# A change to a kernel

A Trainium2 kernel in raw Bass. Each change is traced through the code before it is run; then its result is given, and at the end why.

## The inputs

From the reference program:

~~~python
D_MODEL = 1024
BATCH = 1
SEQ = 256
DEPTH = 2
CHUNK = 64
N_A = DEPTH // 2
N_B = DEPTH - N_A
N_DENSE = (DEPTH + 1) // 2
N_MOE = DEPTH // 2
GMLP_CHUNK = 128
A_FFN = 6 * D_MODEL
A_HALF = A_FFN // 2
A_GROUPS = 8
A_GROUP_DIM = A_HALF // A_GROUPS
B_HEAD_DIM = 64
B_HEADS = D_MODEL // B_HEAD_DIM
Q_BLOCK = 128
D_FF = ((8 * D_MODEL // 3 + 255) // 256) * 256
N_EXPERTS = 8
TOP_K = 2
D_EXPERT = 7 * D_MODEL // 2
RMS_EPS = 1e-6
NEG_INF = -1e30
HEAD_DIM = 64
ROT_DIM = HEAD_DIM // 4
ROPE_THETA = 500000.0
DIL_GROUPS = ((128, 1), (512, 4), (2048, 16))
HEADS_PER_DIL_GROUP = 2
N_HEADS_A = len(DIL_GROUPS) * HEADS_PER_DIL_GROUP
N_HEADS_B = 6
N_HEADS_M = 4
MOBA_BLOCK = 256
MOBA_TOPK = 3
MOBA_Q_CHUNK = 32
N_MEM = 256
D_FF_2 = 4 * D_MODEL
N_BRANCH = 3
WIDTH_A = N_HEADS_A * HEAD_DIM
WIDTH_A_OUT = HEADS_PER_DIL_GROUP * HEAD_DIM
WIDTH_B = N_HEADS_B * HEAD_DIM
WIDTH_M = N_HEADS_M * HEAD_DIM
D_IN = 3 * WIDTH_A + 3 * WIDTH_B + WIDTH_M + N_BRANCH * D_MODEL
def setup_inputs(seed=0):
    out = dict(first_inputs(seed))
    for name, value in second_inputs(seed + 1).items():
        if name != "x":
            out[name + "_2"] = value
    return out
def setup_inputs(seed=0):
    import zlib
    import numpy as np
    out = dict(_drawn_inputs(seed))
    spreads = {}
    factors = {'a_v_norm_g': 3.173,
     'kv_norm_g': 8.0,
     'kv_b_f': 3.658,
     'k_norm_g': 3.925,
     'b_norm_g': 4.478,
     'q_norm_g': 8.0,
     'norm_mix_2': 3.945,
     'norm_mem_2': 8.0}
    for name, (base, spread) in spreads.items():
        noise = np.random.default_rng([zlib.crc32(name.encode()), seed]).standard_normal(out[name].shape)
        drawn = base * np.exp(spread * noise) if base else spread * noise
        out[name] = jnp.asarray(drawn.astype(out[name].dtype))
    for name, factor in factors.items():
        out[name] = (out[name] * factor).astype(out[name].dtype)
    return out
~~~

## The kernel

This version passes the check below. Parts that the changes do not touch are left out, as marked.

~~~python
from contextlib import ExitStack
import concourse.bass as bass
from concourse import mybir
F32 = mybir.dt.float32
F32R = mybir.dt.float32r
BF16 = mybir.dt.bfloat16
I32 = mybir.dt.int32
U32 = mybir.dt.uint32
ALU = mybir.AluOpType
ACT = mybir.ActivationFunctionType
AX = mybir.AxisListType
P = 128
S = 256
NT = S // P
D = 1024
KC = D // P
BANK = 512
# ... lines 18 to 24 left out
D_FF = 2816
NF = D_FF // 256
# ... lines 27 to 30 left out
SLOTS = P
D_FF2 = 4096
NU = D_FF2 // BANK
W_A, W_B, W_M = 384, 384, 256
# ... lines 35 to 38 left out
UNIT = 2048
RING = 3
AHEAD = RING - 1
E_RAW = 7
C_ID, C_TRI, C_IOTA, C_ONES, C_COS = 0, 128, 256, 384, 640
# ... lines 44 to 46 left out
G_A, G_F, G_KV, G_B, G_BT = 0, 8, 16, 24, 32
G_M = 40
G_K, G_Q, G_BF, G_L = 48, 49, 50, 51
N_SML = G_L + DEPTH * 3 * KC
GATES = [0, 1, 4, 5, 2, 3]
QKVG = [("kv", 0), ("kv", 1), ("bi", 0), ("bi", 1), ("kv", 2), ("kv", 3), ("bi", 2), ("bi", 3)]
# ... lines 53 to 79 left out
FIRST, LAYER = unit_numbers()
N_FIRST, N_LAYER = len(FIRST), len(LAYER)
UNITS = {k: n for n, k in enumerate(FIRST)}
# ... lines 83 to 99 left out
T_NUM, T_BANK, T_PREV = {}, {}, {}
def number_fills():
    last = [None, None]
    for where, keys in (("first", T_FIRST), ("layer", T_LAYER)):
        if where == "layer":
            last = [None, None]
        for n, k in enumerate(keys):
            bank = k[-1] % 2
# ... lines 108 to 168 left out
def program(nc, x, mem, cst_d, masks_d, sml_d, gv_d, gm_d, gfin_d, a_w_in, a_w_spatial, a_w_out, f_w_in, f_w_out, kv_w,
# ... lines 170 to 172 left out
    with ctx:
        def sb(name, shape, dt=F32):
            return ctx.enter_context(nc.sbuf_tensor(name, shape, dt))
        def sem(name):
            return ctx.enter_context(nc.semaphore(name))
        raw = sb("raw", [P, RING, UNIT])
        w_hi = sb("w_hi", [P, RING, UNIT], F32R)
        w_lo = sb("w_lo", [P, RING, UNIT], F32R)
        h = sb("h", [P, NT, D])
        xr = sb("xr", [P, NT, D])
        x_hi = sb("x_hi", [P, KC, S], F32R)
        x_lo = sb("x_lo", [P, KC, S], F32R)
        t_hi = sb("t_hi", [P, KC, S], F32R)
        t_lo = sb("t_lo", [P, KC, S], F32R)
# ... lines 187 to 193 left out
        gcur = sb("gcur", [P, 3 * KC])
# ... lines 195 to 209 left out
        ident = cst[:, C_ID:C_ID + P]
# ... lines 211 to 258 left out
        U = ctx.enter_context(nc.psum_tensor("U", [P, 2, BANK], F32))
        T = ctx.enter_context(nc.psum_tensor("T", [P, 2, BANK], F32))
# ... lines 261 to 264 left out
        def pair(n):
            return [U[:, t, :] for t in range(NT)] if n % 2 == 0 else [Y[:, t, :] for t in range(NT)]
# ... lines 267 to 283 left out
        lo_ready = sem("lo_ready")
        unit_used = sem("unit_used")
        t_filled = sem("t_filled")
        t_split = sem("t_split")
        t_done = sem("t_done")
# ... lines 289 to 344 left out
        def used(key, l=None):
            n = UNITS[key] + 1
            return n if l is None else l * N_LAYER + n
        def filled(key, l=None):
            n = T_NUM[key] + 1
            return n if l is None else l * N_TL + n
        def split(key, l=None):
            n = H_NUM[key] + 1
            return n if l is None else l * N_HL + n
        def proj(key, l=None):
            n = PROJ[key] + 1
            return n if l is None else l * N_PL + n
        def hid(key, l=None):
            n = HID[key] + 1
            return n if l is None else l * NU + n
        def norm_no(key, l=None):
            n = NORMS[key] + 1
            return n if l is None else l * 3 + n
        def xr_no(key, l=None):
            n = XRS[key] + 1
            return n if l is None else l * 3 + n
        def rs_no(key, l=None):
# ... lines 367 to 370 left out
        def sums_no(key, l=None):
# ... lines 372 to 377 left out
        def unit_slot(u):
            return u % RING
# ... lines 380 to 383 left out
        def _(sp):
# ... lines 385 to 413 left out
            for u, key in enumerate(FIRST):
                if u >= RING:
                    sp.wait_ge(lo_ready, u + 1 - RING)
                if key[0] == "fu":
                    both = raw[:, unit_slot(u), :].rearrange("p (kc ab n) -> p ab kc n", kc=4, ab=2)
                    for ab in range(2):
                        sp.dma_start(both[:, ab], f_in[key[1], key[2], ab]).then_inc(loaded[unit_slot(u)], 16)
                    continue
                source = first_src[key[0]](*key[1:])
                sp.dma_start(dst(u, source), source).then_inc(loaded[unit_slot(u)], 16)
# ... lines 424 to 428 left out
            with sp.Fori(0, npass) as ps:
                with sp.Fori(0, N_EXP) as e:
                    base = sp.snap((ps * N_EXP + e) * N_EU)
                    for k, key in enumerate(EXPERT):
                        if k == E_RAW - RING:
                            sp.wait_ge(lo_ready, N_FIRST)
# ... lines 435 to 445 left out
            with sp.Fori(0, DEPTH) as l:
                sp.wait_ge(e_lo, units)
                for key in LAYER:
# ... lines 449 to 452 left out
                    sp.wait_ge(lo_ready, l * N_LAYER + (u + 1 - RING))
                    source = layer_src[key[0]](l, *key[1:])
                    sp.dma_start(dst(u, source), source).then_inc(loaded[unit_slot(u)], 16)
            sp.wait_ge(xr_ready, xr_no("M") + DEPTH * 3 + 1)
            sp.dma_start(out.rearrange("b (t p) d -> p (b t) d", p=P), xr[:, :, :]).then_inc(s_out, 16)
# ... lines 458 to 471 left out
        def _(act):
            at = [0]
            def hi(u, l=None):
# ... lines 475 to 477 left out
                if u >= RING:
                    n = u + 1 - RING
                    act.wait_ge(unit_used, n if l is None else l * N_LAYER + n)
                act.activation(w_hi[:, s, :], raw[:, s, :], ACT.Copy).then_inc(hi_ready, 1)
# ... lines 482 to 491 left out
            def split_rows(name, dest, gain, l=None, groups=4, start=0):
                for g in range(start, groups):
                    act.wait_ge(t_filled, filled((name, g), l))
                    b = T_BANK[name, g]
                    if gain is None:
                        last = act.activation(dest[:, 2 * g:2 * g + 2, :].rearrange("p k n -> p (k n)"), T[:, b, :], ACT.Copy)
                    else:
                        for i in range(2):
                            kc = 2 * g + i
                            last = act.activation(dest[:, kc, :], T[:, b, i * S:(i + 1) * S], ACT.Copy,
                                                  scale=gain[:, kc:kc + 1])
                    last.then_inc(t_split, 1)
            def gains(c):
                return sml[:, c:c + KC]
            def evac(key, dest, func, banks, norm, l=None):
                ahead((*key, 1), l)
                act.wait_ge(unit_used, used((*key, 1), l))
# ... lines 509 to 511 left out
            def hidden(key, func, norm, l=None, width=BANK):
                ahead((*key, 0 if key[1] == 0 else 1), l)
                act.wait_ge(unit_used, used((*key, 1), l))
# ... lines 515 to 520 left out
            def split_hidden(key, chunks, buf, after, l=None):
                ahead(after, l)
                for b in range(chunks // 2):
                    k = (*key, b) if chunks == 4 else key
                    act.wait_ge(t_filled, filled(k, l))
# ... lines 526 to 544 left out
            def pT_copy(i, l):
                act.wait_ge(p_turned, item_no(i, l))
                act.activation(pT_sb[:, 0:BANK], U[:, 0, :], ACT.Copy).then_inc(pT_a, 1)
# ... lines 548 to 557 left out
            for c in range(NA):
                hidden(("au", c), ACT.Gelu, "A")
                if c == 0:
                    for j in range(1, NT * A_GROUPS, 2):
                        t, g = j // A_GROUPS, j % A_GROUPS
                        act.wait_ge(t_filled, filled(("sp", j)))
# ... lines 564 to 608 left out
            act.wait_ge(unit_used, N_FIRST)
# ... lines 610 to 619 left out
            with act.Fori(0, npass) as ps:
                g0 = act.snap(ps * (2 * (N_EXP + 1)))
                with act.Fori(0, N_EXP) as e:
# ... lines 623 to 628 left out
                    def e_hi_next():
# ... lines 630 to 633 left out
                        act.activation(w_hi[:, s, :], e_raw(k), ACT.Copy).then_inc(e_hi, 1)
# ... lines 635 to 644 left out
                    for s in range(NS):
                        e_ahead(EU["up", s, 3])
                        act.wait_ge(e_used, base + (EU["up", s, 3] + 1 + RING))
                        if s >= 1:
                            act.wait_ge(e_hid, step0 + s)
                        act.activation(gu[:, 0, :], U[:, 0, :], ACT.Silu).then_inc(e_silu, 1)
# ... lines 651 to 661 left out
            with act.Fori(0, DEPTH) as l:
# ... lines 663 to 679 left out
                def ahead_gate(b):
                    key, hf = gate_unit(b)
# ... lines 682 to 694 left out
                split_rows("yT", x_hi, None, l)
                ahead(("wo", 3), l)
                split_rows("nU", x_hi, gcur[:, 2 * KC:3 * KC], l)
                root("U", NT, l)
                for c in range(NU):
                    hidden(("mu", c), ACT.Relu, "U", l)
                    split_hidden(("mu", c), 4, c % 2, ("mu", 0, 1) if c == 0 else ("md", c - 1, 1), l)
                ahead(("md", NU - 1, 1), l)
# ... lines 703 to 705 left out
        def _(dve):
            at = [0]
# ... lines 708 to 712 left out
            def lo(u, l=None):
                s = unit_slot(u)
                dve.wait_ge(hi_ready, u + 1 if l is None else l * N_LAYER + (u + 1))
                dve.tensor_tensor(w_lo[:, s, :], raw[:, s, :], w_hi[:, s, :].bitcast(F32), ALU.subtract).then_inc(lo_ready, 1)
            def ahead(key, l=None):
                end = N_FIRST if l is None else N_FIRST + N_LAYER
# ... lines 719 to 730 stand in the diff
                refine(NT, rsn[:, LATE[key], :]).then_inc(rs_ready, 1)
            def inverse(n, key, l=None):
                dve.wait_ge(n_sd, norm_no(key, l))
                order(refine(n, rs[:, 0:n]))
            def refine(n, dest):
# ... lines 736 to 740 left out
            def split_rows(name, hi_d, lo_d, gain, l=None, groups=4, start=0):
                for g in range(start, groups):
                    dve.wait_ge(t_split, split((name, g), l))
                    b = T_BANK[name, g]
                    if gain is None:
                        sl = slice(2 * g, 2 * g + 2)
                        last = dve.tensor_tensor(lo_d[:, sl, :].rearrange("p k n -> p (k n)"), T[:, b, :],
                                                 hi_d[:, sl, :].rearrange("p k n -> p (k n)").bitcast(F32), ALU.subtract)
                    else:
                        for i in range(2):
                            kc = 2 * g + i
                            last = dve.scalar_tensor_tensor(lo_d[:, kc, :], T[:, b, i * S:(i + 1) * S], gain[:, kc:kc + 1],
                                                            hi_d[:, kc, :].bitcast(F32), ALU.mult, ALU.subtract)
                    last.then_inc(t_done, 1)
            def gains(c):
                return sml[:, c:c + KC]
# ... lines 757 to 763 left out
            def split_hidden(key, chunks, buf, after, l=None):
                ahead(after, l)
                for b in range(chunks // 2):
# ... lines 767 to 769 left out
                    dve.tensor_tensor(t_lo[:, sl, :].rearrange("p k n -> p (k n)"), T[:, T_BANK[k], :],
                                      t_hi[:, sl, :].rearrange("p k n -> p (k n)").bitcast(F32),
                                      ALU.subtract).then_inc(t_done, 1)
            def add_residual(key, l=None):
# ... lines 774 to 776 left out
                dve.wait_ge(unit_used, used(key, l))
# ... lines 778 to 785 left out
            def softmax(items, beside, finish, l=None):
                for i in range(-1, len(items)):
                    if i >= 0:
                        n = sum(len(o[1]) for o in items[i][1]) * P
                        dve.wait_ge(p_turned, item_no(i, l))
                        dve.tensor_copy(pT_sb[:, BANK:n], U[:, 1, 0:n - BANK]).then_inc(pT_v, 1)
# ... lines 792 to 802 left out
            def over_sums(t, n):
                order(dve.reciprocal(rsum[:, t, 0:n], sums[:, t, 0:n]))
                return dve.tensor_tensor(xr[:, t, 0:n * HD].rearrange("p (o d) -> p o d", d=HD),
                                         o_bank[:, 0:n * HD].rearrange("p (o d) -> p o d", d=HD),
                                         rsum[:, t, 0:n].unsqueeze(2).to_broadcast([P, n, HD]), ALU.mult)
            dve.wait_ge(s_const, 32)
            dve.wait_ge(s_x, 16)
# ... lines 810 to 818 stand in the diff
            dve.wait_ge(s_bf, 2)
            for c in range(NA):
                ahead(("av", c, 1))
                if c == 1:
                    for i in range(2):
                        dve.wait_ge(t_filled, filled(("wsT", i)))
                        dve.tensor_copy(wsT[:, 4 * i:4 * i + 4, :].rearrange("p g n -> p (g n)"),
                                        T[:, T_BANK["wsT", i], :]).then_inc(t_done, 1)
                    dve.wait_ge(t_done, filled(("wsT", 1)))
                    dve.memset(wsT[HD:P, :, 0:HD], 0.0)
                dve.wait_ge(proj_out, proj(("av", c)))
                for t in range(NT):
                    vs = v_a[:, t, c * BANK:(c + 1) * BANK]
# ... lines 832 to 836 left out
                for t in range(NT):
                    vs = v_a[:, t, c * BANK:(c + 1) * BANK]
                    last = dve.tensor_tensor(vs, vs, gv_b[:, c * BANK:(c + 1) * BANK], ALU.mult)
# ... lines 840 to 845 left out
            for j in range(0, NT * A_GROUPS, 2):
                t, g = j // A_GROUPS, j % A_GROUPS
                dve.wait_ge(t_filled, filled(("sp", j)))
                dve.tensor_scalar(v_a[:, t, g * A_GD:(g + 1) * A_GD], T[:, T_BANK["sp", j], 0:A_GD],
                                  sml[:, G_BT + g:G_BT + g + 1], None, ALU.add).then_inc(sp_v, 1)
            dve.wait_ge(sp_v, A_GROUPS * NT // 2)
            dve.wait_ge(sp_a, A_GROUPS * NT // 2)
            dve.sem_inc(t_done, NT * A_GROUPS)
            for c in range(NA):
                gated(("au", c), lambda t: v_a[:, t, c * BANK:(c + 1) * BANK])
# ... lines 856 to 863 stand in the diff
                dve.wait_ge(hid_act, hid(("fu", c)))
                for t in range(NT):
                    last = dve.scalar_tensor_tensor(pr[:, t, 0:256], U[:, t, 256:512], late("F", t), gu[:, t, 0:256],
                                                    ALU.mult, ALU.mult)
                last.then_inc(hid_ready, 1)
                split_hidden(("fu", c), 2, c % 2, ("fu", 0, 1) if c == 0 else ("fd", c - 1))
            add_residual(("fd", NF - 1))
            dve.wait_ge(s_wr, 16)
            order(dve.tensor_copy(wr2[:, :, 0:N_EXP], wr[:, :, :]))
# ... lines 873 to 880 stand in the diff
            last.then_inc(f_diag, 1)
            dve.tensor_copy(sel, ident[:, 0:HEADS].unsqueeze(2).to_broadcast([P, HEADS, P]))
            def head_norm(rows, key, after):
                for t in range(NT):
                    order(dve.tensor_tensor(sq_t[:, t, :], rows[:, t, :], rows[:, t, :], ALU.mult))
# ... lines 886 to 891 left out
                for t in range(NT):
                    r3 = rows[:, t, :].rearrange("p (o d) -> p o d", d=HD)
# ... lines 894 to 896 left out
            ahead(("kv", 0, 1))
            split_rows("nB", t_hi, t_lo, gains(G_B))
            ahead(("kv", 1, 1))
            dve.wait_ge(proj_out, proj(("kv", 1)))
# ... lines 901 to 903 left out
            head_norm(q_t, "Q", ("kv", 2, 0))
            order(dve.memset(sq_t[:, :, :], 0.0))
            dve.wait_ge(t_filled, filled(("fT", 0)))
            order(dve.tensor_copy(fe[0:HEADS, :], T[0:HEADS, 0, S:2 * S]))
            dve.tensor_tensor(fz[0:HEADS, :], T[0:HEADS, 0, 0:S], fe[0:HEADS, :], ALU.mult).then_inc(t_done, 1)
            dve.wait_ge(t_done, filled(("fT", 0)))
# ... lines 910 to 915 left out
            for g in range(4):
                dve.wait_ge(t_filled, filled(("kT", g)))
                dve.tensor_scalar(kT[:, 2 * g:2 * g + 2, :].rearrange("p k n -> p (k n)"), T[:, T_BANK["kT", g], :],
                                  sml[:, G_K:G_K + 1], None, ALU.mult).then_inc(t_done, 1)
# ... lines 920 to 924 left out
            for g in range(4):
                dve.wait_ge(t_filled, filled(("qT", g)))
# ... lines 927 to 931 left out
                last.then_inc(t_done, 1)
            ahead(("kv", 3, 1))
            def output_gate(t):
                dve.tensor_tensor(xr[:, t, :], xr[:, t, :], gate_t[:, t, :], ALU.mult).then_inc(xr_ready, 1)
# ... lines 936 to 1004 left out
            def gather_lo(b, n):
                dve.wait_ge(e_ghi, n)
                dve.tensor_tensor(x_lo[:, 4 * b:4 * b + 4, 0:SLOTS], Y[:, 3 - b, :].rearrange("p (k n) -> p k n", k=4),
                                  x_hi[:, 4 * b:4 * b + 4, 0:SLOTS].bitcast(F32), ALU.subtract).then_inc(e_glo, 1)
            def put_back(j, n, banks):
                dve.wait_ge(e_scat, n)
                hs = h[:, j // 2, j % 2 * BANK:(j % 2 + 1) * BANK]
                dve.tensor_tensor(hs, hs, banks[j], ALU.add).then_inc(e_add, 1)
            in_loop = [Y[:, 2, :], Y[:, 3, :], Y[:, 2, :], Y[:, 3, :]]
            with dve.Fori(0, npass) as ps:
                dispatch(0)
                with dve.Fori(0, N_EXP) as e:
# ... lines 1017 to 1021 left out
                    def e_lo_next():
# ... lines 1023 to 1025 left out
                        dve.tensor_tensor(w_lo[:, s, :], e_raw(k), w_hi[:, s, :].bitcast(F32), ALU.subtract).then_inc(e_lo, 1)
# ... lines 1027 to 1034 left out
                    for s in range(NS):
                        e_ahead(EU["up", s, 3])
                        dve.wait_ge(e_silu, step0 + (s + 1))
                        dve.tensor_tensor(pr[:, 0, :], gu[:, 0, :], U[:, 1, :], ALU.mult).then_inc(e_hid, 1)
# ... lines 1039 to 1041 left out
                        sl = slice(4 * (s % 2), 4 * (s % 2) + 4)
                        dve.tensor_tensor(t_lo[:, sl, 0:SLOTS], T[:, s % 2, :].rearrange("p (k n) -> p k n", k=4),
                                          t_hi[:, sl, 0:SLOTS].bitcast(F32), ALU.subtract).then_inc(e_tlo, 1)
# ... lines 1045 to 1047 left out
                        if s == 2:
                            dve.wait_ge(e_turn, n + 1)
                            dve.tensor_copy(comb, Y[:, 2, 0:S]).then_inc(e_comb, 1)
# ... lines 1051 to 1055 left out
            with dve.Fori(0, DEPTH) as l:
                at[0] = N_FIRST
                steps[0], steps[1] = 0, dve.snap(l * V_STEPS_LAYER + first_steps)
                dve.tensor_copy(gcur[:, :], sml[:, bass.ds(l * (3 * KC) + G_L, 3 * KC)]).then_inc(g_cur, 1)
                dve.wait_ge(e_scat, npass * (N_EXP * E_SCAT) + E_SCAT)
                dve.wait_ge(y_tile, l * 2 + sums_no("bo"))
                add_tile(0)
                dve.wait_ge(unit_used, l * N_LAYER + N_FIRST)
                add_tile(1).then_inc(h_done, 1)
                lo(N_FIRST, l)
# ... lines 1066 to 1072 stand in the diff
                split_rows("nMem", t_hi, t_lo, gcur[:, KC:2 * KC], l)
                dve.wait_ge(s_mem, l * 16 + 16)
                row_scale(memr, "Mem", l)
                ahead(("mk", 0, 1), l)
                dve.wait_ge(proj_out, proj(("in", NQ - 1), l))
# ... lines 1078 to 1092 left out
                def ahead_gate(b):
                    key, hf = gate_unit(b)
                    ahead((*key, hf), l)
                ahead_gate(0)
                for g in range(4):
                    dve.wait_ge(t_filled, filled(("qT2", g), l))
# ... lines 1099 to 1103 left out
                    last.then_inc(t_done, 1)
                ahead_gate(1)
                for g in range(4):
                    dve.wait_ge(t_filled, filled(("kT2", g), l))
                    dve.tensor_copy(kT[:, 2 * g:2 * g + 2, :].rearrange("p k n -> p (k n)"),
                                    T[:, T_BANK["kT2", g], :]).then_inc(t_done, 1)
# ... lines 1110 to 1116 left out
                def gate_branch(br, t, src):
                    for n in range(2):
                        gs = gat[:, t, br * D + n * BANK:br * D + (n + 1) * BANK]
                        last = dve.tensor_tensor(gs, gs, src(t, n), ALU.mult)
                    return last
                sums_Y = lambda t, n: Y[:, 2 * t + n, :]
                sums_UT = lambda t, n: (U, T)[t][:, n, :]
                ahead(("pj", 0), l)
                dve.wait_ge(proj_out, proj(("in", NQ + GATES[-1]), l))
                dve.wait_ge(unit_used, used(("pj", 0), l))
# ... lines 1127 to 1134 left out
                for t in range(NT):
                    last = dve.tensor_tensor(xr[:, t, :], gat[:, t, 0:D], gat[:, t, 2 * D:3 * D], ALU.add)
                order(last)
                for t in range(NT):
                    if t == 0:
                        dve.wait_ge(pj_sums, l * 2 + 2)
                    else:
                        dve.wait_ge(unit_used, used(("pj", 2), l))
                    gate_branch(1, t, sums_Y).then_inc(branch, 1)
# ... lines 1144 to 1155 stand in the diff
                ahead(("md", NU - 1, 1), l)
                assert steps[0] == V_STEPS_LAYER, steps
            steps[0], steps[1] = first_steps + DEPTH * V_STEPS_LAYER, None
            dve.wait_ge(y_tile, DEPTH * 2 + sums_no("bo"))
            add_tile(0)
            dve.wait_ge(unit_used, N_FIRST + DEPTH * N_LAYER)
            add_tile(1).then_inc(h_done, 1)
            after_h(DEPTH * 2 + 4)
            for t in range(NT):
                last = dve.scalar_tensor_tensor(xr[:, t, :], h[:, t, :], 1.0, h[:, t, :], ALU.mult, ALU.mult,
# ... lines 1166 to 1171 left out
            for t in range(NT):
                last = dve.scalar_tensor_tensor(xr[:, t, :], h[:, t, :], rs[:, t:t + 1], gfin, ALU.mult, ALU.mult)
            last.then_inc(xr_ready, 1)
        @block.tensor
        def _(pe):
            def products(acc, a_hi, a_lo, b_hi, b_lo, first, last):
# ... lines 1178 to 1186 stand in the diff
                last.then_inc(unit_used, 1)
            def up_tile(key, hf, t, banks, a_hi, a_lo):
                s = unit_slot(UNITS[(*key, hf)])
                for q in range(4):
                    kc = 4 * hf + q
                    w = slice(q * BANK, (q + 1) * BANK)
                    tok = slice(t * P, (t + 1) * P)
# ... lines 1194 to 1202 stand in the diff
                up_unit(key, hf, side, a_hi, a_lo, l)
            def beside_half(key, hf, t, a_hi, a_lo, l=None):
                if t == 0:
                    if hf == 0:
                        pe.wait_ge(proj_out, proj(key, l) - 1)
                    pe.wait_ge(lo_ready, used((*key, hf), l))
                last = up_tile(key, hf, t, side, a_hi, a_lo)
                if t == NT - 1:
                    last.then_inc(unit_used, 1)
            def down(key, a_hi, a_lo, first, final, l=None, banks=None):
                u = UNITS[key]
                s = unit_slot(u)
                pe.wait_ge(lo_ready, used(key, l))
                for t in range(NT):
                    for q in range(2):
                        for n in range(2):
                            w = slice(q * D + n * BANK, q * D + (n + 1) * BANK)
                            tok = slice(t * P, (t + 1) * P)
                            last = products(Y[:, 2 * t + n, :], a_hi[:, q, tok], a_lo[:, q, tok], w_hi[:, s, w], w_lo[:, s, w],
                                            first and q == 0, final and q == 1)
                    if final and t == 0:
                        last.then_inc(y_tile, 1)
                last.then_inc(unit_used, 1)
            def fill(key, l=None):
                prev = T_PREV[key]
                if prev is not None:
                    pe.wait_ge(t_done, filled(prev, l))
# ... lines 1230 to 1241 stand in the diff
                    k = (*key, b) if chunks == 4 else key
                    bank = fill(k, l)
                    for i in range(2):
                        for t in range(NT):
# ... lines 1246 to 1256 stand in the diff
                    for i in units:
                        sl = slice(4 * (c % 2) + 2 * i, 4 * (c % 2) + 2 * i + 2)
                        key = (dname, c, i) if per == 2 else (dname, c)
                        down(key, t_hi[:, sl, :], t_lo[:, sl, :], c == 0 and i == 0, c == n_chunks - 1 and i == per - 1, l)
# ... lines 1261 to 1267 stand in the diff
                        downs(c - 1, range(0, 1))
                    turn_hidden((name, c), chunks, l)
                    if c >= 1:
                        downs(c - 1, range(1, per))
                downs(n_chunks - 1, range(per))
            def spatial():
                for j in range(NT * A_GROUPS):
                    t, g = j // A_GROUPS, j % A_GROUPS
                    pe.wait_ge(v_ready, t + 1)
                    if j < 2:
                        bank = fill(("sp", j))
                    else:
                        pe.wait_ge((sp_v, sp_a)[j % 2], j // 2)
                        bank = T[:, T_BANK["sp", j], :]
                    pe.matmul(bank[:, 0:A_GD], wsr[:, t, g, :], v_a[:, t, g * A_GD:(g + 1) * A_GD], start=True, stop=True)\
                        .then_inc(t_filled, 1)
            def softmax(items, value, beside, l=None):
                def logits(i):
# ... lines 1286 to 1288 left out
                    for o, tiles in items[i][1]:
                        for head, kp, kt, v, mask, forget in tiles:
                            dst = logit_bank[:, c:c + P]
                            q = qz[:, head, items[i][0] * P:(items[i][0] + 1) * P]
                            keys = slice(kt * P, (kt + 1) * P)
# ... lines 1294 to 1302 left out
                for i in range(len(items)):
# ... lines 1304 to 1306 left out
                    for j in range(n):
                        last = pe.transpose(U[:, j // 4, j % 4 * P:(j % 4 + 1) * P], p_sb[:, j * P:(j + 1) * P], ident)
# ... lines 1309 to 1317 left out
                    for o, tiles in outs:
                        for m, tile in enumerate(tiles):
                            last = pe.matmul(o_bank[:, o * HD:(o + 1) * HD], pT_sb[:, j * P:(j + 1) * P], value(tile),
                                             start=m == 0, stop=m == len(tiles) - 1)
                            j += 1
# ... lines 1323 to 1332 stand in the diff
                        for q in range(4):
                            last = pe.transpose(bank[:, q * P:(q + 1) * P], ws[:, 4 * i + q, :], ident)
                        last.then_inc(t_filled, 1)
# ... lines 1336 to 1347 stand in the diff
            bank = fill(("fT", 0))
            for n, part in enumerate((x_hi, x_lo)):
                for kc in range(KC):
                    last = pe.matmul(bank[0:HEADS, 0:S], wf[:, kc, :], part[:, kc, :].bitcast(F32),
                                     start=n == 0 and kc == 0, stop=n == 1 and kc == KC - 1)
            pe.wait_ge(f_diag, 1)
            for t in range(NT):
                last = pe.matmul(bank[0:HEADS, S + t * P:S + (t + 1) * P], ones[:, 0:HEADS], diag[:, t, :], start=True, stop=True)
            last.then_inc(t_filled, 1)
            def turn_heads(name, rows):
                for g in range(4):
                    bank = fill((name, g))
                    for i in range(2):
                        for t in range(NT):
                            c = (2 * g + i) * P
                            last = pe.transpose(bank[:, i * S + t * P:i * S + (t + 1) * P], rows[:, t, c:c + P], ident)
                    last.then_inc(t_filled, 1)
            for hf in range(2):
                beside_unit(("kv", 2), hf, True, x_hi, x_lo)
            pe.wait_ge(v_ready, NT + 1)
            turn_heads("kT", k_t)
            beside_unit(("kv", 3), 0, False, x_hi, x_lo)
            pe.wait_ge(v_ready, NT + 2)
            turn_heads("qT", q_t)
            beside_unit(("kv", 3), 1, False, x_hi, x_lo)
            pe.wait_ge(t_done, filled(("qT", 3)))
            pe.wait_ge(proj_out, proj(("bi", 1)))
            pe.wait_ge(ncum_ready, 1)
            pe.wait_ge(s_bf, 2)
            def beside1(i):
                for n in BESIDE1[i + 1]:
                    u, t = n // NT, n % NT
# ... lines 1380 to 1389 stand in the diff
            pe.wait_ge(r_wr, 1)
            for t in range(NT):
                for n, part in enumerate((x_hi, x_lo)):
                    for kc in range(KC):
                        last = pe.matmul(U[:, t, 0:2 * N_EXP], part[:, kc, t * P:(t + 1) * P], wr2[:, kc, :],
                                         start=n == 0 and kc == 0, stop=n == 1 and kc == KC - 1)
            last.then_inc(r_logits, 1)
            pe.wait_ge(r_chosen, 1)
            pe.matmul(U[:, 0, 16:16 + N_EXP], tri, chosen[:, 0, :], start=True, stop=True)
            pe.matmul(U[:, 1, 16:16 + N_EXP], ones, chosen[:, 0, :], start=True, stop=False)
            pe.matmul(U[:, 1, 16:16 + N_EXP], tri, chosen[:, 1, :], start=False, stop=True)
            pe.matmul(U[:, 0, 32:32 + N_EXP], ones, chosen[:, 0, :], start=True, stop=False)
            pe.matmul(U[:, 0, 32:32 + N_EXP], ones, chosen[:, 1, :], start=False, stop=True).then_inc(r_place, 1)
            pe.wait_ge(xr_ready, xr_no("M"))
            def gather(b, disp_no):
                pe.wait_ge(e_disp, disp_no)
                for q in range(4):
                    kc = 4 * b + q
                    for t in range(NT):
                        last = pe.matmul(Y[:, 3 - b, q * SLOTS:(q + 1) * SLOTS], xr[:, t, kc * P:(kc + 1) * P], disp[:, t, :],
                                         start=t == 0, stop=t == NT - 1)
                last.then_inc(e_gath, 1)
            def put_back(j, bank):
                t, n = j // 2, j % 2
                pe.matmul(bank, comb[:, t * P:(t + 1) * P], ye[:, n * BANK:(n + 1) * BANK],
                          start=True, stop=True).then_inc(e_scat, 1)
            npass = pe.alloc_register("npass")
            with pe.Fori(0, npass) as ps:
# ... lines 1418 to 1420 left out
                with pe.Fori(0, N_EXP) as e:
# ... lines 1422 to 1426 left out
                    tok = slice(0, SLOTS)
# ... lines 1428 to 1454 left out
                    for s in range(NS):
# ... lines 1456 to 1466 left out
                        if s == 2:
                            pe.wait_ge(e_add, scat0 + 4)
                            for t in range(NT):
                                last = pe.transpose(Y[:, 2, t * P:(t + 1) * P], dispg[:, t, :], ident)
# ... lines 1471 to 1476 left out
                        for q in range(4):
                            last = pe.transpose(T[:, s % 2, q * P:(q + 1) * P], pr[:, 0, q * P:(q + 1) * P], ident)
# ... lines 1479 to 1484 left out
            passes = pe.value_load(npass_i[0:1, 0:1], min_val=1, max_val=2)
            pe.wait_ge(e_y, passes * N_EXP + 1)
            pe.wait_ge(e_comb, passes * N_EXP + 1)
            pe.wait_ge(e_glo, passes * (2 * N_EXP))
            for j in range(E_SCAT):
# ... lines 1490 to 1498 stand in the diff
                pe.wait_ge(t_done, filled(("nMem", 3), l))
                project(("mk", 0), NQ, t_hi, t_lo, l)
                def gates(b):
                    key, hf = gate_unit(b)
                    beside_unit(key, hf, b == 0, x_hi, x_lo, l)
                def gates_half(n):
                    key, hf = gate_unit(n // NT)
                    beside_half(key, hf, n % NT, x_hi, x_lo, l)
# ... lines 1507 to 1515 left out
                for name, cols in (("qT2", q_at), ("kT2", k_at)):
                    for g in range(4):
                        bank = fill((name, g), l)
                        for i in range(2):
                            rows, c = cols[2 * g + i]
                            for t in range(NT):
                                last = pe.transpose(bank[:, i * S + t * P:i * S + (t + 1) * P], rows[:, t, c:c + P], ident)
                        last.then_inc(t_filled, 1)
                    gates(1 if name == "qT2" else 2)
                pe.wait_ge(t_done, filled(("kT2", 3), l))
                def value(tile):
                    which, head = tile[3]
                    rows, c = {"a": (qkv, a0 + 2 * W_A), "b": (qkv, b0 + 2 * W_B), "m": (km, W_M)}[which]
# ... lines 1529 to 1535 left out
                pe.wait_ge(t_done, filled(("oT2", 2), l))
                def branch_part(kc, t):
                    u, q = ("pj", kc // 2), kc % 2
                    s = unit_slot(UNITS[u])
                    tok = slice(t * P, (t + 1) * P)
                    for n in range(2):
                        w = slice(q * D + n * BANK, q * D + (n + 1) * BANK)
                        acc = (U, T)[t][:, n, :] if kc in (1, 2) else Y[:, 2 * t + n, :]
                        last = products(acc, t_hi[:, kc, tok], t_lo[:, kc, tok], w_hi[:, s, w], w_lo[:, s, w],
                                        kc in (0, 1, 3), kc in (0, 2, 5))
                    return last
                pe.wait_ge(lo_ready, used(("pj", 0), l))
# ... lines 1548 to 1552 left out
                last.then_inc(unit_used, 1)
                pe.wait_ge(lo_ready, used(("pj", 1), l))
                for kc, signal in ((2, pj_sums), (3, unit_used)):
                    if kc == 3:
                        pe.wait_ge(branch, l * 4 + 1)
                    for t in range(NT):
                        last = branch_part(kc, t)
                    last.then_inc(signal, 1)
                pe.wait_ge(lo_ready, used(("pj", 2), l))
                for t, signal in ((0, pj_sums), (1, unit_used)):
                    for kc in (4, 5):
# ... lines 1564 to 1576 stand in the diff
    c = np.zeros((P, N_CST), np.float32)
    c[:, C_ID:C_ID + P] = np.eye(P)
    c[:, C_TRI:C_TRI + P] = q < k
    c[:, C_IOTA:C_IOTA + P] = k
    c[:, C_ONES:C_ONES + S] = 1.0
    allowed = [q >= k, k >= q, (q >= k) & ((q - k) % 4 == 0), (q - k) % 4 == 0,
# ... lines 1583 to 1585 left out
    angle = np.arange(S, dtype=np.float32)[:, None] * inv_freq[None, :]
# ... lines 1587 to 1592 left out
def kernel(**inputs):
# ... lines 1594 to 1599 left out
    for at, name in ((G_A, "a_norm_g"), (G_F, "f_norm_g"), (G_KV, "kv_norm_g"), (G_B, "b_norm_g"), (G_M, "m_norm_g")):
        sml[:, at:at + KC] = a[name].reshape(KC, P).T
# ... lines 1602 to 1605 left out
    for l in range(DEPTH):
        for j, name in enumerate(("norm_mix_2", "norm_mem_2", "norm_mlp_2")):
            at = G_L + (l * 3 + j) * KC
# ... lines 1609 to 1622 left out
~~~

## The check

Each version is built for the chip and then run in the instruction-level simulator with its race detector on. The run must end, and the outputs must be finite and agree with the reference within bounds. A version can fail by a data race, a semaphore race, a deadlock, NaN or inf, wrong values, a read of memory that it has not written, or a refusal by the build. The simulator fills memory that was never written with NaN and refuses most reads of bytes that still belong to an earlier tile.

## Change 1, to the kernel above

~~~diff
--- before.py
+++ after.py
@@ -719,12 +719,14 @@
                 while at[0] < min(UNITS[key] + AHEAD + 1, end):
                     lo(at[0], l)
                     at[0] += 1
-            def row_scale(src, key, l=None):
+            def row_scale(src, key, l=None, between=None):
                 for t in range(NT):
                     last = dve.scalar_tensor_tensor(xr[:, t, :], src[:, t, :], 1.0, src[:, t, :], ALU.mult, ALU.mult,
                                                     accum_out=ss[:, t:t + 1])
                 order(last)
                 dve.tensor_scalar(var[:, 0:NT], ss[:, 0:NT], 1.0 / D, EPS, ALU.mult, ALU.add).then_inc(n_var, 1)
+                if between:
+                    between()
                 if key not in LATE:
                     return inverse(NT, key, l)
                 dve.wait_ge(n_sd, norm_no(key, l))
@@ -810,9 +812,8 @@
             split_rows("nA", x_hi, x_lo, gains(G_A), groups=2)
             lo(0)
             at[0] = 1
-            split_rows("nA", x_hi, x_lo, gains(G_A), start=2)
+            row_scale(h, "A", between=lambda: split_rows("nA", x_hi, x_lo, gains(G_A), start=2))
             ahead(("av", 0, 0))
-            row_scale(h, "A")
             dve.wait_ge(s_mask, 16)
             dve.tensor_copy(identb[:, :], ident).then_inc(s_bf, 1)
             dve.tensor_copy(maskb[:, :, :].rearrange("p m n -> p (m n)"), mask_f).then_inc(s_bf, 1)
@@ -856,8 +857,8 @@
                 split_hidden(("au", c), 4, c % 2, ("au", 0, 1) if c == 0 else ("ad", c - 1, 1))
             add_residual(("ad", NA - 1, 1))
             after_h(1)
-            split_rows("nF", x_hi, x_lo, gains(G_F))
-            row_scale(h, "F")
+            split_rows("nF", x_hi, x_lo, gains(G_F), groups=2)
+            row_scale(h, "F", between=lambda: split_rows("nF", x_hi, x_lo, gains(G_F), start=2))
             dve.wait_ge(rs_ready, rs_no("F"))
             for c in range(NF):
                 ahead(("fu", c, 0 if c == 0 else 1))
@@ -873,8 +874,8 @@
             dve.tensor_tensor(wr2[:, :, N_EXP:2 * N_EXP], wr[:, :, :], wr2[:, :, 0:N_EXP].bitcast(F32),
                               ALU.subtract).then_inc(r_wr, 1)
             after_h(2)
-            split_rows("nKV", x_hi, x_lo, gains(G_KV))
-            row_scale(h, "KV")
+            split_rows("nKV", x_hi, x_lo, gains(G_KV), groups=2)
+            row_scale(h, "KV", between=lambda: split_rows("nKV", x_hi, x_lo, gains(G_KV), start=2))
             dve.wait_ge(rs_ready, rs_no("KV"))
             for t in range(NT):
                 last = dve.tensor_scalar(diag[:, t, :], ident, late("KV", t), None, ALU.mult)
@@ -1066,7 +1067,10 @@
                 at[0] += 1
                 after_h(l * 2 + 4)
                 dve.wait_ge(g_cur, l + 1)
-                split_rows("nX", x_hi, x_lo, gcur[:, 0:KC], l)
+                split_rows("nX", x_hi, x_lo, gcur[:, 0:KC], l, groups=2)
+                lo(N_FIRST + 1, l)
+                at[0] += 1
+                split_rows("nX", x_hi, x_lo, gcur[:, 0:KC], l, start=2)
                 ahead(("in", 0, 0), l)
                 row_scale(h, "X", l)
                 ahead(("in", 1, 1), l)
@@ -1144,12 +1148,13 @@
                     dve.wait_ge(branch, l * 4 + 3 + t)
                     dve.tensor_tensor(xr[:, t, :], xr[:, t, :], gat[:, t, D:2 * D], ALU.add).then_inc(xr_ready, 1)
                 ahead(("pj", 1), l)
-                split_rows("yT", x_hi, x_lo, None, l)
+                split_rows("yT", x_hi, x_lo, None, l, groups=2)
                 ahead(("pj", 2), l)
+                split_rows("yT", x_hi, x_lo, None, l, start=2)
                 add_residual(("wo", 3), l)
                 after_h(l * 2 + 5)
-                split_rows("nU", x_hi, x_lo, gcur[:, 2 * KC:3 * KC], l)
-                row_scale(h, "U", l)
+                split_rows("nU", x_hi, x_lo, gcur[:, 2 * KC:3 * KC], l, groups=2)
+                row_scale(h, "U", l, between=lambda: split_rows("nU", x_hi, x_lo, gcur[:, 2 * KC:3 * KC], l, start=2))
                 for c in range(NU):
                     gated(("mu", c), lambda t: gu[:, t, :], l)
                     split_hidden(("mu", c), 4, c % 2, ("mu", 0, 1) if c == 0 else ("md", c - 1, 1), l)
@@ -1178,9 +1183,7 @@
                 pe.matmul(acc, a_hi, b_hi, start=first, stop=False)
                 pe.matmul(acc, a_lo, b_hi, start=False, stop=False)
                 return pe.matmul(acc, a_hi, b_lo, start=False, stop=last)
-            def up_unit(key, hf, banks, a_hi, a_lo, l=None, fresh=None):
-                if fresh:
-                    pe.wait_ge(t_done, filled((fresh, 2 * hf + 1), l))
+            def up_unit(key, hf, banks, a_hi, a_lo, l=None):
                 pe.wait_ge(lo_ready, used((*key, hf), l))
                 for t in range(NT):
                     last = up_tile(key, hf, t, banks, a_hi, a_lo)
@@ -1194,9 +1197,35 @@
                     last = products(banks[t], a_hi[:, kc, tok], a_lo[:, kc, tok], w_hi[:, s, w], w_lo[:, s, w],
                                     kc == 0, kc == KC - 1)
                 return last
-            def up(key, banks, a_hi, a_lo, l=None, fresh=None):
+            def up(key, banks, a_hi, a_lo, l=None):
                 for hf in range(2):
-                    up_unit(key, hf, banks, a_hi, a_lo, l, fresh)
+                    up_unit(key, hf, banks, a_hi, a_lo, l)
+            def turn_and_up(name, key, banks, l=None):
+                turn_group(name, h, 0, l)
+                turn_group(name, h, 1, l)
+                for hf in range(2):
+                    s = unit_slot(UNITS[(*key, hf)])
+                    pe.wait_ge(lo_ready, used((*key, hf), l))
+                    for g in (2 * hf, 2 * hf + 1):
+                        pe.wait_ge(t_done, filled((name, g), l))
+                        for kc in (2 * g, 2 * g + 1):
+                            w = slice(kc % 4 * BANK, (kc % 4 + 1) * BANK)
+                            for t in range(NT):
+                                tok = slice(t * P, (t + 1) * P)
+                                last = products(banks[t], x_hi[:, kc, tok], x_lo[:, kc, tok], w_hi[:, s, w], w_lo[:, s, w],
+                                                kc == 0, kc == KC - 1)
+                        if g % 2 == 1:
+                            last.then_inc(unit_used, 1)
+                        if hf == 0:
+                            turn_group(name, h, g + 2, l)
+            def turn_and_down(name, dname, l=None):
+                turn_group(name, xr, 0, l)
+                turn_group(name, xr, 1, l)
+                for i in range(4):
+                    pe.wait_ge(t_done, filled((name, i), l))
+                    down((dname, i), x_hi[:, 2 * i:2 * i + 2, :], x_lo[:, 2 * i:2 * i + 2, :], i == 0, i == 3, l)
+                    if i < 2:
+                        turn_group(name, xr, i + 2, l)
             def beside_unit(key, hf, first, a_hi, a_lo, l=None):
                 if hf == 0 and not first:
                     pe.wait_ge(proj_out, proj(key, l) - 1)
@@ -1230,12 +1259,14 @@
                 return T[:, T_BANK[key], :]
             def turn_rows(name, rows, l=None, groups=4):
                 for g in range(groups):
-                    bank = fill((name, g), l)
-                    for i in range(2):
-                        for t in range(NT):
-                            c = (2 * g + i) * P
-                            last = pe.transpose(bank[:, i * S + t * P:i * S + (t + 1) * P], rows[:, t, c:c + P], ident)
-                    last.then_inc(t_filled, 1)
+                    turn_group(name, rows, g, l)
+            def turn_group(name, rows, g, l=None):
+                bank = fill((name, g), l)
+                for i in range(2):
+                    for t in range(NT):
+                        c = (2 * g + i) * P
+                        last = pe.transpose(bank[:, i * S + t * P:i * S + (t + 1) * P], rows[:, t, c:c + P], ident)
+                last.then_inc(t_filled, 1)
             def turn_hidden(key, chunks, l=None):
                 pe.wait_ge(hid_ready, hid(key, l))
                 for b in range(chunks // 2):
@@ -1246,11 +1277,11 @@
                             c = (2 * b + i) * P
                             last = pe.transpose(bank[:, i * S + t * P:i * S + (t + 1) * P], pr[:, t, c:c + P], ident)
                     last.then_inc(t_filled, 1)
-            def project(key, n, a_hi, a_lo, l=None, fresh=None):
+            def project(key, n, a_hi, a_lo, l=None):
                 if n >= 2:
                     pe.wait_ge(proj_out, proj(key, l) - 2)
-                up(key, pair(n), a_hi, a_lo, l, fresh)
-            def mlp(name, dname, n_chunks, chunks, per, l=None, fresh=None):
+                up(key, pair(n), a_hi, a_lo, l)
+            def mlp(name, dname, n_chunks, chunks, per, l=None, norm=None):
                 def downs(c, units):
                     last_fill = (name, c, chunks // 2 - 1) if chunks == 4 else (name, c)
                     pe.wait_ge(t_done, filled(last_fill, l))
@@ -1261,7 +1292,10 @@
                 for c in range(n_chunks):
                     if c >= 1:
                         pe.wait_ge(hid_ready, hid((name, c - 1), l))
-                    up((name, c), pair(0), x_hi, x_lo, l, fresh if c == 0 else None)
+                    if c == 0 and norm:
+                        turn_and_up(norm, (name, c), pair(0), l)
+                    else:
+                        up((name, c), pair(0), x_hi, x_lo, l)
                     if name == "au" and c == 0:
                         spatial()
                     if c >= 1:
@@ -1323,10 +1357,11 @@
                     last.then_inc(pv_done, 1)
             pe.wait_ge(s_const, 32)
             pe.wait_ge(s_x, 16)
-            turn_rows("nA", h)
+            turn_and_up("nA", ("av", 0), pair(0))
             for c in range(NA):
-                project(("av", c), c, x_hi, x_lo, fresh="nA" if c == 0 else None)
-                if c == 0:
+                if c >= 1:
+                    project(("av", c), c, x_hi, x_lo)
+                else:
                     pe.wait_ge(s_wsp, 16)
                     for i in range(2):
                         bank = fill(("wsT", i))
@@ -1336,12 +1371,14 @@
             pe.wait_ge(proj_out, proj(("av", NA - 1)))
             mlp("au", "ad", NA, 4, 2)
             pe.wait_ge(h_done, 1)
-            turn_rows("nF", h)
-            mlp("fu", "fd", NF, 2, 1, fresh="nF")
+            mlp("fu", "fd", NF, 2, 1, norm="nF")
             pe.wait_ge(h_done, 2)
-            turn_rows("nKV", h)
+            turn_and_up("nKV", QKVG[0], pair(0))
             for n in range(4):
-                project(QKVG[n], n, *((x_hi, x_lo) if QKVG[n][0] == "kv" else (t_hi, t_lo)), fresh={0: "nKV", 2: "nB"}.get(n))
+                if n == 2:
+                    pe.wait_ge(t_done, filled(("nB", 3)))
+                if n >= 1:
+                    project(QKVG[n], n, *((x_hi, x_lo) if QKVG[n][0] == "kv" else (t_hi, t_lo)))
                 if n == 0:
                     turn_rows("nB", h)
             pe.wait_ge(s_wf, 16)
@@ -1380,10 +1417,7 @@
                     beside_half(("bi", 2 + u // 2), u % 2, t, t_hi, t_lo)
             softmax(ITEMS1, lambda tile: v_t[:, tile[2], tile[3][1] * HD:(tile[3][1] + 1) * HD], beside1)
             pe.wait_ge(xr_ready, xr_no("O"))
-            turn_rows("oT", xr)
-            pe.wait_ge(t_done, filled(("oT", 3)))
-            for i in range(4):
-                down(("bo", i), x_hi[:, 2 * i:2 * i + 2, :], x_lo[:, 2 * i:2 * i + 2, :], i == 0, i == 3)
+            turn_and_down("oT", "bo")
             pe.wait_ge(h_done, 3)
             turn_rows("nM", h)
             pe.wait_ge(t_done, filled(("nM", 3)))
@@ -1490,9 +1524,10 @@
                 put_back(j, Y[:, j, :])
             with pe.Fori(0, DEPTH) as l:
                 pe.wait_ge(h_done, l * 2 + 4)
-                turn_rows("nX", h, l)
+                turn_and_up("nX", ("in", 0), pair(0), l)
                 for c in range(NQ):
-                    project(("in", c), c, x_hi, x_lo, l, fresh="nX" if c == 0 else None)
+                    if c >= 1:
+                        project(("in", c), c, x_hi, x_lo, l)
                     if c == 1:
                         pe.wait_ge(s_mem, l * 16 + 16)
                         turn_rows("nMem", memr, l)
@@ -1564,13 +1599,9 @@
                         last = branch_part(kc, t)
                     last.then_inc(signal, 1)
                 pe.wait_ge(xr_ready, xr_no("Y", l))
-                turn_rows("yT", xr, l)
-                pe.wait_ge(t_done, filled(("yT", 3), l))
-                for i in range(4):
-                    down(("wo", i), x_hi[:, 2 * i:2 * i + 2, :], x_lo[:, 2 * i:2 * i + 2, :], i == 0, i == 3, l)
+                turn_and_down("yT", "wo", l)
                 pe.wait_ge(h_done, l * 2 + 5)
-                turn_rows("nU", h, l)
-                mlp("mu", "md", NU, 4, 2, l, fresh="nU")
+                mlp("mu", "md", NU, 4, 2, l, norm="nU")
 def constants(np):
     i = np.arange(P)
     q, k = i[:, None], i[None, :]
~~~

### Trace

1. Hunks in order.
- DVE `row_scale` gains `between`, called after the `n_var` increment. It touches `xr`, `ss`, `var`.
- DVE nA, nF, nKV: groups 0-1 are split first, groups 2-3 inside `row_scale`. These touch `x_lo`, the T banks and `t_done`.
- DVE nX: `lo(N_FIRST + 1, l)` moves between the two halves of the split.
- DVE yT: `ahead(("pj", 2), l)` moves between the halves. nU is treated like nF.
- PE: `fresh` is removed from `up_unit` and `up`. `turn_and_up` and `turn_and_down` are new (T, U or Y, `unit_used`, `t_filled`). `turn_group` is factored out.
- PE `mlp` gains `norm`. Call sites nA, nF, nKV, oT, nX, yT, nU change. nB gets one explicit wait at n == 2.

2. T numbering. `turn_and_up` issues groups 0, 1, then 2 after group 0's products and 3 after group 1's. Fills stay in the order 0,1,2,3 and precede wsT, nB, nMem and the hidden turns, as before. `turn_and_down` also gives 0,1,2,3. `T_NUM`, `H_NUM` and the `filled` counts still match.

3. Products of `turn_and_up`. hf=0 takes g=0,1 (kc 0..3); hf=1 takes g=2,3 (kc 4..7). The weight column is `kc % 4 * BANK`, which equals q in `up_tile`. `start` is at kc 0 and `stop` at kc 7 for each of the two U banks. Transposes between them write T, a different bank, so the open group in U keeps its written-bits. `if g % 2 == 1` gives one `unit_used` increment per hf, on a matmul; the Trainium skill's TensorE page has matmuls completing in program order. Total of two, as before.

4. T bank reuse. The prior fill of group 2's bank is group 0, and `fill` waits `t_done` for it. DVE reads that bank after `t_split`, so the ACT read precedes too. Group 3 follows group 1 likewise. ACT writes `x_hi[:, 4:6]` while PE reads chunks 0..3: disjoint. Closed by `pe.wait_ge(t_done, filled((name, g), l))` before each group's products.

5. Could nA deadlock? PE needs unit 0's `lo_ready` before it turns group 2. DVE runs `lo(0)` after groups 0-1 and before `row_scale`. PE then does kc 0,1, turns group 2, does kc 2,3, turns group 3. DVE's `between` gets both. Unit 1 is needed only at hf=1, after both turns; `ahead(("av", 0, 0))` supplies it. `row_scale` waits `n_sd` after `between`; ACT's root waits on `n_var` before it raises `n_sd`, and `n_var` is already raised before `between`. This closes.

6. nF and nU: is the first weight unit split before groups 2-3? With AHEAD = 2, the last `split_hidden` covers only up to ad(NA-1,1). The body of `add_residual` is partly left out. In the layer, before this change, `ahead(("pj", 2), l)` reached wo 1 only, yet `add_residual(("wo", 3), l)` waits `unit_used` of wo 3. No other code lies between, so wo 2 and wo 3 must be split inside `add_residual`, before that wait. An `ahead(key, l)` there would also cover the next two units: fu(0,0),(0,1); kv(0,0),(0,1); mu(0,0),(0,1). Those splits would precede `h_done`, hence the PE turns, and the matching ACT `hi` must then also precede ACT's splits, or the earlier version would have stopped. The three omitted lines fit this, though they are not visible.

7. nX. DVE has done `lo(N_FIRST, l)`, then groups 0-1, then `lo(N_FIRST + 1, l)`, which waits for ACT's `hi`. Suppose ACT does that `hi` only after all four of its nX splits. PE turns groups 2 and 3 needing only `t_done` of 0 and 1 and unit `N_FIRST`, all available. ACT finishes its splits, does the `hi`, and DVE continues. No cycle arises. `at[0]` goes to N_FIRST+2, so `ahead(("in", 0, 0), l)` starts at unit N_FIRST+2 without repeating one. `lo_ready` keeps unit order.

8. yT. PE: down wo 0, turn 2, down wo 1, turn 3. So wo 1 must be split before group 3 can be filled. `ahead(("pj", 1), l)` reaches pj 1 + 2 = wo 0; `ahead(("pj", 2), l)` reaches wo 1 and now stands before `start=2`. DVE is correct. ACT's `split_rows("yT", x_hi, None, l)` is one run of four groups; its `hi` for wo 1 must come before. Printed `ahead(("wo", 3), l)` comes after. Would that stop? Yes, if lines 682 to 694 do not already reach wo 1: ACT would await fill 3, PE `lo` of wo 1, DVE `hi` of wo 1. Those lines are left out. The slot wait for that `hi` is pj 1's use, which PE reaches once DVE raises `branch`, and DVE first waits for ACT's last gate evacuation, so an `ahead` of pj 2 behind that evacuation is feasible. No printed line shows a fault.

9. oT is the same shape: bo 0 and bo 1 must be split on both engines before group 3. The DVE and ACT code there is left out. The last unit before bo appears to be bi(3,1), used beside the softmax; an `ahead` naming it reaches exactly bo 0 and bo 1. Open on unseen lines, with no printed contradiction.

10. Weaker waits: `down` into Y now starts after `t_done` of group 0 instead of 3. Y's former readers in yT are the DVE `gate_branch` products, before `xr_ready` is raised. For oT the gate evacuations feed `output_gate`, which raises `xr_ready`, so they also come first. `down` reads chunks 2i and 2i+1, which group i wrote. Closes.

11. `row_scale` now squares into `xr` before groups 2-3 are split. Those groups are turned from `h`, not `xr`. The previous `xr` readers, PE's yT turns, precede the wo products, whose `unit_used` `add_residual` awaited. `between` contains no `order`, so `V_STEPS_LAYER` holds. The DVE order on `ss` is kept by `order(last)`, and `var` is signalled by `n_var`. Could ACT be blocked ahead of root? An `ahead` there waits at most for units whose PE use depends on groups 0-1. Closes.

12. nKV and nB. kv 0 is done by `turn_and_up`, then nB is turned, then n=1 uses kv 1 with `x_hi`. n=2 is bi 0, guarded by `pe.wait_ge(t_done, filled(("nB", 3)))`. DVE's `ahead(("kv", 0, 1))` before the nB split reaches kv(1,1), enough for n=1. The old `fresh` waits for nB are thus replaced, and those for the other norms are in `turn_and_up`.

13. Remaining uses of `fresh`: every caller and definition in the diff drops it. `turn_group` is a closure defined before the calls run, although textually after `turn_and_up`. `row_scale(h, "X", l)` still binds by position.

14. Weighing. Memory ordering, flags and counts close. The main danger is a wait cycle at the third and fourth group of yT or oT, resting on unseen lines. The DVE edits at nX and yT place weight splits where the new PE order needs them. The riskiest access is the wo 1 product before turn 3, closed on DVE by the moved `ahead(("pj", 2), l)`. The forecast is a pass, with deadlock as the alternative.

Verdict before the run: it passes the check (chance of passing: 80 in 100).

### Result

The version passed the check.

## Why change 1 passed

A near version deadlocked:

~~~text
DeadlockException: Deadlock detected!
simulate(): machine quiescent with 42 timeline(s) still parked — deadlock:
  core 0 I-10815: parked on SemWait { wait: SyncWait { sync_type: semaphore, id: 116, ant_name: Some("lo_ready"), wait_mode: sem_ge_reg, wait_value: None, wait_reg: Some("SP_tmp_888") }, receive_overhead_ns: 0 }
  core 0 I-1152: parked on SemWait { wait: SyncWait { sync_type: semaphore, id: 133, ant_name: Some("h_done"), wait_mode: sem_ge_imm, wait_value: Some(8), wait_reg: None }, receive_overhead_ns: 8 }
[cut]
~~~

From that version to this one:

~~~diff
--- before.py
+++ after.py
@@ -1149,6 +1149,7 @@
                     dve.tensor_tensor(xr[:, t, :], xr[:, t, :], gat[:, t, D:2 * D], ALU.add).then_inc(xr_ready, 1)
                 ahead(("pj", 1), l)
-                split_rows("yT", x_hi, x_lo, None, l)
+                split_rows("yT", x_hi, x_lo, None, l, groups=2)
                 ahead(("pj", 2), l)
+                split_rows("yT", x_hi, x_lo, None, l, start=2)
                 add_residual(("wo", 3), l)
                 after_h(l * 2 + 5)
~~~

The risk is the wait cycle that `turn_and_down` opens on yT. PE now turns groups 0 and 1, runs `down` on wo 0, turns group 2, runs `down` on wo 1, and only then turns group 3. That `down` waits for the DVE split of unit wo 1: `pe.wait_ge(lo_ready, used(key, l))`.

With `AHEAD = RING - 1 = 2`, `ahead(("pj", 1), l)` reaches wo 0 and `ahead(("pj", 2), l)` reaches wo 1. The second call now stands before `split_rows("yT", x_hi, x_lo, None, l, start=2)`, so wo 1 is split before DVE waits for group 3.

In the near version all four groups were split first. DVE waited on `t_split` of group 3, ACT on its fill, PE on `lo_ready` for wo 1, and DVE could not issue that split: a closed cycle, read from code. The only differing lines are the split into two calls around `ahead`.

The message shows an SP-register wait on `lo_ready` and a wait on `h_done` for 8, which is reached only by the `add_tile(1).then_inc(h_done, 1)` after the layer loop. Both are likely downstream of the cycle; the shown part does not name its members. The rule comes from the code's own wait order.

On a chip. No chip run of this version is shown, and a pass in the simulator leaves that open.

The trace in hindsight. The forecast was right. Step 8 decided it: it placed wo 0 and wo 1 at the two `ahead` calls and called the moved call necessary. Its ACT half rested on left-out lines; the pass settles, for the simulator, that ACT reaches wo 1 in time. Step 11 is false in "PE's yT turns, precede the wo products": group 2 is turned after wo 0 and group 3 after wo 1. The turns precede only wo 2 and wo 3; since `add_residual` waits for wo 3, its conclusion stands. Step 14 is false where it says that the new PE order needs the DVE edit at nX: PE fills nX groups 2 and 3 with unit `N_FIRST` alone, as step 7 says, and needs the next unit only at hf=1. Only the yT edit is needed for the order. Steps 6 and 9 rested on left-out lines of `add_residual` and the bo section, and the ACT clause in step 11 and the oT readers in step 10 on guesses; the pass leaves no deadlock there in simulation.

To carry over. When a tensor-engine sequence interleaves transposes with products, check for each later group that the weight unit consumed before its fill is split ahead of the wait for that group on every engine that issues in order.
